# Gated two-branch convolution trunk with top-two routed experts and final normalization

A Trainium2 kernel in raw Bass, and a series of changes to it. Each change is traced through the code, then its result is given.

The kernel normalizes prompt and sample tokens, runs `GROUPS` of projection matmuls through a ring of six weight slots, and applies two gated causal convolutions with cached history. The tensor engine rotates the groups over banks 0 to 3 and the auxiliary transposes and small matmuls over banks 4 to 7, while the scalar and vector engines read the results and count them on `act_grp`, `dve_grp`, `act_aux` and `dve_aux`. A router then sorts tokens into items of 64 rows per expert, and a runtime loop over `items` gathers rows, runs gate, up and down projections, and stores each result through `y_half` to `y_rows` in DRAM. Indirect loads fetch two expert rows per token, which are weighted, added and normalized. Every order between engines and DMAs comes from hand-written semaphore counts.

## The inputs

The reference program's inputs, by name, type and shape:

~~~text
x_prompt: float32 [1, 256, 1024]
x_sample: float32 [8, 16, 1024]
cache_conv_a: float32 [1, 8, 2, 1024]
cache_conv_b: float32 [1, 8, 30, 1024]
norm1_g: float32 [1, 1024]
w_in: float32 [1, 1024, 7168]
gate_b: float32 [1, 2048]
conv_a_w: float32 [1, 3, 1024]
w_out_a: float32 [1, 1024, 1024]
conv_b_w: float32 [1, 31, 1024]
conv_b_b: float32 [1, 1024]
ln_b_g: float32 [1, 1024]
ln_b_b: float32 [1, 1024]
w_out_b: float32 [1, 1024, 1024]
b_out_b: float32 [1, 1024]
w_o: float32 [1, 1024, 1024]
norm2_g: float32 [1, 1024]
router_group_w: float32 [1, 1024, 4]
router_group_b: float32 [1, 4]
router_expert_w: float32 [1, 1024, 32]
router_expert_b: float32 [1, 32]
exp_w_gate: float32 [1, 32, 1024, 512]
exp_w_up: float32 [1, 32, 1024, 512]
exp_w_down: float32 [1, 32, 512, 1024]
final_norm_g: float32 [1024]
~~~

## The kernel

This version passes the check below. Parts that the changes do not touch are left out, as marked.

~~~python
from contextlib import ExitStack
import concourse.bass as bass
from concourse import mybir
F32 = mybir.dt.float32
I32 = mybir.dt.int32
U32 = mybir.dt.uint32
BF16 = mybir.dt.bfloat16
ALU = mybir.AluOpType
ACT = mybir.ActivationFunctionType
AX = mybir.AxisListType
P = 128
def trunk_program(nc, x_prompt, x_sample, cache_a, cache_b, norm1_g, w_in, gate_b, conv_a_w, w_out_a, conv_b_w,
                  conv_b_b, ln_b_g, ln_b_b, w_out_b, b_out_b, w_o, norm2_g, group_w, group_b, expert_w, expert_b,
                  w_gate, w_up, w_down, final_g, y_prompt, y_sample, new_a_prompt, new_a_sample, new_b_prompt,
                  new_b_sample):
    D = x_prompt.shape[2]
    NP = x_prompt.shape[1]
    NS, TS = x_sample.shape[0], x_sample.shape[1]
    N = NP + NS * TS
    NT = N // P
    KB = D // P
    KA_TAPS, KB_TAPS = conv_a_w.shape[1], conv_b_w.shape[1]
    HA, HB = KA_TAPS - 1, KB_TAPS - 1
    NE, DE = w_gate.shape[1], w_gate.shape[3]
    NG = group_w.shape[2]
    EPG = NE // NG
    HK = DE // P
    T = 64
    HALF = 512
    RING = 6
    MAX_ITEMS = NE + 2 * N // T
    R = NG + NE
    BIG = 1.0e30
    PA = HA + NP
    SA = HA + TS
    PB, SB = HB + NP, HB + TS
    WA, WB = PA + NS * SA, PB + NS * SB
    SECTION = {"B": 0, "C": 1, "H": 2, "GA": 3, "GB": 4, "gA": 5, "gB": 6}
    CHUNKS = [("GB", 0), ("GA", 0), ("GB", 1), ("GA", 1), ("C", 0), ("H", 0), ("C", 1), ("H", 1), ("B", 0),
              ("B", 1), ("Wa", 0), ("Wa", 1), ("gA", 0), ("gA", 1), ("gB", 0), ("gB", 1), ("Wb", 0), ("Wb", 1),
              ("Wo", 0), ("Wo", 1)]
    NCH = len(CHUNKS)
    GROUPS = []
# ... lines 44 to 46 left out
    BY_ACT = ("GB", "C", "Wa", "gA", "gB")
    CHUNK_END = [1 + max(i for i, x in enumerate(GROUPS) if x[2] == q) for q in range(NCH)]
    NBANK = 4
    def group(s, m):
        return [i for i, x in enumerate(GROUPS) if x[0] == s and x[1] == m][0]
    AUX = [("vec", 0, "dve")]
# ... lines 53 to 55 left out
    OUT_TILES = ["ap", "as", "bp", "bs0", "bs1"]
# ... lines 57 to 60 left out
    def aux(name, j=0):
        return AUX.index([a for a in AUX if a[0] == name and a[1] == j][0])
    V_N1, V_GATE, V_CA, V_CB = 0, 1, 3, 3 + KA_TAPS
    V_CBB = V_CB + KB_TAPS
    V_LNG, V_LNB, V_BO = V_CBB + 1, V_CBB + 2, V_CBB + 3
    NV = V_BO + 1
    y_rows = nc.dram_tensor("expert_rows", (MAX_ITEMS * T, D), F32, kind="Internal").ap()
    with ExitStack() as ctx:
        def sb(name, shape, dt=F32):
            return ctx.enter_context(nc.sbuf_tensor(name, shape, dt))
        def sem(name):
            return ctx.enter_context(nc.semaphore(name))
        bank = [ctx.enter_context(nc.psum_tensor(f"bank{i}", [P, 512], F32)) for i in range(8)]
# ... lines 74 to 97 left out
        def ua_new(m, tap):
            s = ua_k[:, m, PA:WA].rearrange("p (s n) -> p s n", s=NS)
            return ua_k[:, m, tap:tap + NP], s[:, :, tap:tap + TS]
        def ub_new(m, tap):
            s = ub_k[:, m, PB:WB].rearrange("p (s n) -> p s n", s=NS)
            return ub_k[:, m, tap:tap + NP], s[:, :, tap:tap + TS]
        def both(t):
            return t[:, 0:NP], t[:, NP:N].rearrange("p (s n) -> p s n", s=NS)
# ... lines 106 to 123 left out
        def scratch(n, rows=P):
            a = rt[0:rows, cols[0]:cols[0] + n]
            cols[0] += n
            return a
# ... lines 128 to 165 left out
        xe_ready = sem("xe_ready")
        gate_up_done = sem("gate_up_done")
        hid_turned = sem("hid_turned")
        hidT_ready = sem("hidT_ready")
        part_ready = [sem(f"part{i}_ready") for i in range(3)]
        rest_ready = sem("rest_ready")
        blank_zero = sem("blank_zero")
        sig_ready = sem("sig_ready")
        hid_ready = sem("hid_ready")
        down_done = sem("down_done")
        y_ready = sem("y_ready")
        y_stored = [sem(f"y_stored{i}") for i in range(2)]
        slots_ready = sem("slots_ready")
        all_stored = sem("all_stored")
        rows_in = [sem(f"rows_in{i}") for i in range(2 * NT)]
        final_ready = sem("final_ready")
        y_out = sem("y_out")
        def wait_group_read(eng, g):
            by_act = GROUPS[g][0] in BY_ACT
            n = sum((x[0] in BY_ACT) == by_act for x in GROUPS[:g + 1])
            eng.wait_ge(act_grp if by_act else dve_grp, n)
        def wait_aux_read(eng, a):
            n = sum(x[2] == AUX[a][2] for x in AUX[:a + 1])
            eng.wait_ge(act_aux if AUX[a][2] == "act" else dve_aux, n)
        def slot_fill(q):
            return q % RING, 16 * (q // RING + 1)
# ... lines 192 to 197 left out
        def wide(slot):
            return ring[slot][:, :].rearrange("p (k c) -> p k c", k=KB)
        def deep(slot):
            return ring[slot][:, :].rearrange("p (k c) -> p k c", k=HK)
# ... lines 202 to 223 left out
        OUT_ROWS = [HA, NS * HA, HB, NS // 2 * HB, NS // 2 * HB]
        nbs = new_b_sample.rearrange("l s h d -> (l s h) d")
        OUT_DST = [new_a_prompt.rearrange("l b h d -> (l b h) d"), new_a_sample.rearrange("l s h d -> (l s h) d"),
                   new_b_prompt.rearrange("l b h d -> (l b h) d"), nbs[0:NS // 2 * HB, :], nbs[NS // 2 * HB:, :]]
        ACT_AUX_NEW = sum(x[2] == "act" for x in AUX[:aux("mean")])
        WO_LAST = [[i for i, x in enumerate(GROUPS) if x == ("Wo", t, NCH - 1)][0] for t in range(NT)]
        XE = bank[0][:, 0:KB * T]
        G, U = bank[1][0:T, :], bank[1][T:2 * T, :]
        HT = bank[2][:, 0:HK * T]
        Y = bank[3]
        block = ctx.enter_context(nc.Block())
        @block.sync
        def _(sp):
            sp.dma_start(x_tok[:, 0:NP // P, :], x_prompt[0].rearrange("(i p) d -> p i d", p=P)).then_inc(x_in, 16)
            sp.dma_start(x_tok[:, NP // P, :], x_sample.rearrange("s t d -> (s t) d")).then_inc(x_in, 16)
            sp.wait_ge(vec_in, 16 * 8)
            for q, (s, half) in enumerate(CHUNKS):
                if q >= RING:
                    sp.wait_ge(grp_done, CHUNK_END[q - RING])
                src = w_sq[s][:, :, half * HALF:(half + 1) * HALF] if s in w_sq else \
                    w_in_k[:, :, SECTION[s] * D + half * HALF:SECTION[s] * D + (half + 1) * HALF]
                sp.dma_start(wide(q % RING), src).then_inc(weights_in[q % RING], 16)
            def expert_weights(e, par, first):
                for c in range(3):
                    q = NCH + 3 * par + c
                    if first:
                        sp.wait_ge(grp_done, CHUNK_END[q - RING])
                    else:
                        sp.wait_ge([gate_up_done, gate_up_done, down_done][c], last_item)
                    dst, src = (deep(q % RING), w_dn) if c == 2 else (wide(q % RING), w_gu[c])
                    sp.dma_start(dst, src[e, :, :, :] if first else
                                 src[bass.ds(e, 1), :, :, :].rearrange("e p k c -> p (e k) c"))\
                      .then_inc(weights_in[q % RING], 16)
            expert_weights(0, 0, True)
            expert_weights(1, 1, True)
            sp.wait_ge(tables_ready, 1)
            with sp.Fori(1, NE // 2) as pair:
                for par in range(2):
                    last_item = sp.value_load(table[0:1, bass.ds(pair * 2 + (NE + par - 1), 1)], min_val=1, max_val=MAX_ITEMS)
                    expert_weights(pair * 2 + par, par, False)
        @block.gpsimd
        def _(pool):
            pool.memset(ident[:], 0.0).then_inc(consts, 1)
            pool.memset(ones[:], 1.0).then_inc(consts, 1)
            pool.wait_ge(consts, 2)
# ... lines 269 to 274 left out
            pool.iota(down_rank, pattern=[[-1, NE]], base=NE, channel_multiplier=0,
                      allow_small_or_imprecise_dtypes=True).then_inc(consts, 1)
            pool.memset(ua_k[:, :, 0:HA], 0.0).then_inc(hist_zero, 1)
            pool.memset(ub_k[:, :, 0:HB], 0.0).then_inc(hist_zero, 1)
            for a in (aux("xT", KB - 2), aux("xT", KB - 1)):
                wait_aux_read(pool, a)
            pool.memset(n_tok[:, NT - 1, :], 0.0).then_inc(blank_zero, 1)
            wait_group_read(pool, group("GA", KB - 1))
            pool.wait_ge(blank_zero, 1)
            for h in range(2):
                pool.dma_start(
                    y_rows[NE * T:MAX_ITEMS * T, h * HALF:(h + 1) * HALF].rearrange("(a p) d -> p a d", p=P),
                    n_tok[:, NT - 1, 0:HALF].unsqueeze(1).to_broadcast([P, (MAX_ITEMS - NE) * T // P, HALF]))\
                    .then_inc(y_stored[h], 16)
            wait_group_read(pool, group("H", KB - 1))
            for m in range(KB):
                for src, first, last_col, h in ((ua_k[:, m, PA:WA], 0, SA, HA), (ub_k[:, m, PB:WB], NS * HA, SB, HB)):
                    pool.tensor_copy(tails[:, m, first:first + NS * h].rearrange("p (s n) -> p s n", s=NS),
                                     src.rearrange("p (s n) -> p s n", s=NS)[:, :, last_col - h:last_col])\
                        .then_inc(tails_ready, 1)
            for m in range(KB):
                wait_group_read(pool, group("Wa", m))
                wait_group_read(pool, group("gA", m))
                pool.tensor_tensor(merged[:, m, :], merged[:, m, :], tmp[:, m % 4, :], ALU.mult)\
                    .then_inc(gate_a_merged, 1)
            for m in range(KB):
                pool.wait_ge(gate_a_merged, m + 1)
                wait_group_read(pool, group("Wb", m))
                pool.tensor_tensor(merged[:, m, :], merged[:, m, :], cva[:, m, :], ALU.add).then_inc(gate_b_merged, 1)
            for i in range(NT):
                pool.wait_ge(part_ready[0], i + 1)
                pool.tensor_tensor(n_tok[:, i, :], n_tok[:, i, :], parts[0][:, i, :], ALU.subtract)\
                    .then_inc(rest_ready, 1)
            for i in range(NT):
                pool.wait_ge(part_ready[1], i + 1)
                pool.tensor_tensor(parts[2][:, i, :], n_tok[:, i, :], parts[1][:, i, :], ALU.subtract)\
                    .then_inc(part_ready[2], 1)
            pool.wait_ge(tables_ready, 1)
            for h in range(2):
                pool.wait_ge(y_stored[h], 16)
            items = pool.value_load(table[0:1, 2 * NE:2 * NE + 1], min_val=NE, max_val=MAX_ITEMS)
            with pool.Fori(0, items) as i:
                pool.wait_ge(y_ready, i + 1)
                for h in range(2):
                    pool.dma_start(y_rows[bass.ds(i * T, T), h * HALF:(h + 1) * HALF], y_half[h * T:(h + 1) * T, :])\
                        .then_inc(y_stored[h], 16)
            pool.wait_ge(slots_ready, 1)
            pool.wait_ge(all_stored, 1)
            for i in range(NT):
                for c in range(2):
                    pool.indirect_dma_start(
                        out=(rowsA if c == 0 else rowsB)[:, i, :], out_offset=None, in_=y_rows,
                        in_offset=bass.IndirectOffsetOnAxis(ap=slot_u32[c][:, i:i + 1], axis=0))\
                        .then_inc(rows_in[2 * i + c], 16)
        @block.scalar
        def _(act):
            rows = [(V_N1, norm1_g), (V_GATE, gate_b.rearrange("l (a d) -> (l a) d", d=D)),
                    (V_CA, conv_a_w.rearrange("l k d -> (l k) d")), (V_CB, conv_b_w.rearrange("l k d -> (l k) d")),
                    (V_CBB, conv_b_b), (V_LNG, ln_b_g), (V_LNB, ln_b_b), (V_BO, b_out_b)]
            for r, src in rows:
                act.dma_start(stage[r:r + src.shape[0], 0, :], src).then_inc(vec_in, 16)
            act.wait_ge(x_in, 32)
            for i in range(NT):
                act.activation(cva[:, :, :].rearrange("p k n -> p (k n)")[:, i * D:(i + 1) * D], x_tok[:, i, :],
                               ACT.Square, accum_out=small[:, i:i + 1]).then_inc(ssq_ready, 1)
            act.wait_ge(root_in, 1)
            act.activation(small[:, 8:8 + NT], small[:, 4:4 + NT], ACT.Sqrt).then_inc(root_out, 1)
            def read_aux(a):
                name, j, eng = AUX[a]
                if eng != "act":
                    return
                b = bank[4 + a % 4]
                act.wait_ge(aux_done, a + 1)
                if name == "xT":
                    act.wait_ge(dve_aux, 1)
                    act.activation(xT[:, j, :], b[:, 0:N], ACT.Copy, scale=vec[:, j, V_N1:V_N1 + 1])\
                       .then_inc(act_aux, 1)
                elif name == "cb":
                    t, mh = j // 2, j % 2
                    for m in range(4):
                        dst = ub_k[:, 4 * mh + m, PB:WB].rearrange("p (s n) -> p s n", s=NS)[
                            :, 4 * t:4 * t + 4, 0:HB]
                        src = b[:, m * 4 * HB:(m + 1) * 4 * HB].rearrange("p (s n) -> p s n", s=4)
                        last = act.activation(dst, src, ACT.Copy)
                    last.then_inc(act_aux, 1)
                elif name == "new":
                    t, half = j // 2, j % 2
                    n = OUT_ROWS[t]
                    if t < 2 and half == 0:
                        wait_aux_read(act, aux("ca"))
                    if t >= 2 and half == 0:
                        act.wait_ge(stage_out[t % 2], 16 * (t // 2))
                    act.activation(stage[0:n, t % 2, half * 512:(half + 1) * 512], b[0:n, :], ACT.Copy)\
                       .then_inc(act_aux, 1)
                    if half == 1:
                        wait_aux_read(act, a)
                        act.dma_start(OUT_DST[t], stage[0:n, t % 2, :]).then_inc(stage_out[t % 2], 16)
                elif name == "x2T":
                    act.activation(xT[:, j, :], b[:, 0:N], ACT.Copy).then_inc(act_aux, 1)
            for a in range(aux("ca")):
                read_aux(a)
            act.wait_ge(weights_in[1], 16)
            act.dma_start(stage[0:NS * HA, 1, :], cache_a.rearrange("l s h d -> (l s h) d")).then_inc(cache_in, 16)
            act.dma_start(cvb[0:NS // 2 * HB, :, :].rearrange("p k n -> p (k n)")[:, 0:2 * D].rearrange(
                "p (t d) -> p t d", t=2), cache_b.rearrange("l (t s) h d -> (l s h) t d", t=2))\
                .then_inc(cache_in, 16)
            for g, (s, m, q) in enumerate(GROUPS):
                if g == group("GB", 4):
                    for a in range(aux("ca"), aux("new", 0)):
                        read_aux(a)
                if s in BY_ACT:
                    act.wait_ge(grp_done, g + 1)
                    b = bank[g % NBANK][:, 0:N]
                    if s == "GB":
                        if m >= 4:
                            wait_group_read(act, group("GA", m - 4))
                        act.activation(tmp[:, m % 4, :], b, ACT.Sigmoid).then_inc(act_grp, 1)
                    elif s == "C":
                        wait_group_read(act, group("GA", m + 4) if m < 4 else group("H", m - 4))
                        act.activation(tmp[:, m % 4, :], b, ACT.Copy).then_inc(act_grp, 1)
                    elif s == "Wa":
                        if m == 0:
                            act.wait_ge(aux_done, aux("mean"))
                            for h in range(2):
                                act.wait_ge(y_stored[h], 16)
                        act.activation(merged[:, m, :], b, ACT.Copy).then_inc(act_grp, 1)
                    elif s == "gA":
                        if m < 4:
                            wait_group_read(act, group("H", m + 4))
                        else:
                            act.wait_ge(gate_a_merged, m - 3)
# ... lines 406 to 413 left out
                if g == group("gB", 3):
                    for k in range(KB):
                        act.wait_ge(centred, k + 1)
                        act.activation(sq[:, k, :], cvb[:, k, :], ACT.Square).then_inc(squared, 1)
            act.wait_ge(conv_b_ops, 2 * KB * KB_TAPS)
            act.wait_ge(act_aux, ACT_AUX_NEW)
            act.dma_start(g2, norm2_g.to_broadcast([P, D])).then_inc(g_in, 16)
            act.dma_start(gf, final_g.rearrange("(a d) -> a d", a=1).to_broadcast([P, D])).then_inc(g_in, 16)
            act.dma_start(rw[:, :, 0:NG], group_w.rearrange("l (k p) g -> p (l k) g", p=P)).then_inc(rw_in, 16)
            act.dma_start(rw[:, :, NG:R], expert_w.rearrange("l (k p) g -> p (l k) g", p=P)).then_inc(rw_in, 16)
            act.dma_start(rbias[:, 0:NG], group_b.to_broadcast([P, NG])).then_inc(rw_in, 16)
            act.dma_start(rbias[:, NG:R], expert_b.to_broadcast([P, NE])).then_inc(rw_in, 16)
            act.wait_ge(root_in, 2)
            act.activation(sq[:, 0, :], sq[:, 1, :], ACT.Sqrt).then_inc(root_out, 1)
# ... lines 428 to 431 left out
            for i in range(NT):
                wait_group_read(act, WO_LAST[i])
                if i:
                    act.wait_ge(ssq_ready, NT + i)
                act.activation(junk, x_tok[:, i, :], ACT.Square, accum_out=small[:, i:i + 1]).then_inc(ssq_ready, 1)
            act.wait_ge(root_in, 3)
            act.activation(small[:, 8:8 + NT], small[:, 4:4 + NT], ACT.Sqrt).then_inc(root_out, 1)
            for a in range(aux("x2T", 0), aux("logit")):
                read_aux(a)
            for i in range(NT):
                act.wait_ge(aux_done, aux("x2T", KB - 1) + 1)
                act.activation(parts[0][:, i, :], n_tok[:, i, :], ACT.Copy).then_inc(part_ready[0], 1)
            act.wait_ge(exp_in, 1)
            act.activation(gexp, gexp, ACT.Exp).then_inc(exp_out, 1)
            act.activation(dexp, dexp, ACT.Exp).then_inc(exp_out, 1)
            for i in range(NT):
                act.wait_ge(rest_ready, i + 1)
                act.activation(parts[1][:, i, :], n_tok[:, i, :], ACT.Copy).then_inc(part_ready[1], 1)
            act.wait_ge(tables_ready, 1)
            items = act.value_load(table[0:1, 2 * NE:2 * NE + 1], min_val=NE, max_val=MAX_ITEMS)
            xe_f = xe.rearrange("p k t -> p (k t)")
            act.wait_ge(gathered, 1)
            act.activation(xe_f, XE, ACT.Copy).then_inc(xe_ready, 1)
            with act.Fori(0, items) as i:
                act.wait_ge(gate_up_done, i + 1)
                act.activation(sig, G, ACT.Silu).then_inc(sig_ready, 1)
                act.wait_ge(hid_turned, i + 1)
                act.activation(hidT.rearrange("p k t -> p (k t)"), HT, ACT.Copy).then_inc(hidT_ready, 1)
                act.wait_ge(gathered, i + 2)
                act.activation(xe_f, XE, ACT.Copy).then_inc(xe_ready, 1)
            for i in range(NT):
                act.wait_ge(final_ready, i + 1)
                if i:
                    act.wait_ge(ssq_ready, 2 * NT + i)
                act.activation(junk, x_tok[:, i, :], ACT.Square, accum_out=small[:, 16 + i:17 + i]).then_inc(ssq_ready, 1)
            act.wait_ge(root_in, 4)
            act.activation(small[:, 24:24 + NT], small[:, 20:20 + NT], ACT.Sqrt).then_inc(root_out, 1)
            for i in range(NT):
                act.wait_ge(normed, 2 * NT + i + 1)
                dst = y_prompt[0, i * P:(i + 1) * P, :] if i < NP // P else y_sample.rearrange("s t d -> (s t) d")
                act.dma_start(dst, n_tok[:, i, :]).then_inc(y_out, 16)
            act.wait_ge(y_out, 16 * NT)
            act.wait_ge(stage_out[0], 48)
            act.wait_ge(stage_out[1], 32)
        @block.vector
        def _(dve):
            chain = [0]
            def link(ins):
                chain[0] += 1
                ins.then_inc(dve_chain, 1)
                dve.wait_ge(dve_chain, chain[0])
            def rms_scale(n_ssq, n_root, src, mid, root, inv):
                dve.wait_ge(ssq_ready, n_ssq)
                dve.tensor_scalar(mid, src, 1.0 / D, 1e-6, ALU.mult, ALU.add).then_inc(root_in, 1)
                dve.wait_ge(root_out, n_root)
                link(dve.reciprocal(inv, root))
            rms_scale(NT, 1, small[:, 0:NT], small[:, 4:4 + NT], small[:, 8:8 + NT], small[:, 12:12 + NT])
            for i in range(NT):
                dve.tensor_scalar(n_tok[:, i, :], x_tok[:, i, :], small[:, 12 + i:13 + i], None, ALU.mult)\
                   .then_inc(normed, 1)
            def read_aux(a):
                name, j, eng = AUX[a]
                if eng != "dve":
                    return
                b = bank[4 + a % 4]
                dve.wait_ge(aux_done, a + 1)
                if name == "vec":
                    dve.tensor_copy(vec[:, :, :].rearrange("p k v -> p (k v)"), b[:, 0:KB * NV]).then_inc(dve_aux, 1)
                elif name == "xT":
                    dve.wait_ge(dve_aux, 1)
                    dve.tensor_scalar(xT[:, j, :], b[:, 0:N], vec[:, j, V_N1:V_N1 + 1], None, ALU.mult)\
                       .then_inc(dve_aux, 1)
                elif name == "ca":
                    for m in range(KB):
                        dst = ua_k[:, m, PA:WA].rearrange("p (s n) -> p s n", s=NS)[:, :, 0:HA]
                        src = b[:, m * NS * HA:(m + 1) * NS * HA].rearrange("p (s n) -> p s n", s=NS)
                        last = dve.tensor_copy(dst, src)
                    last.then_inc(dve_aux, 1)
                elif name == "x2T":
                    dve.tensor_copy(xT[:, j, :], b[:, 0:N]).then_inc(dve_aux, 1)
            for a in range(aux("ca")):
                read_aux(a)
            conv_b_at = {}
            ops = [0]
            def conv_b(half, tap):
                for m in range(4 * half, 4 * half + 4):
                    w = vec[:, m, V_CB + tap:V_CB + tap + 1]
                    for part, (src, dst) in enumerate(zip(ub_new(m, tap), both(cvb[:, m, :]))):
                        if tap == 0:
                            ins = dve.tensor_scalar(dst, src, w, vec[:, m, V_CBB:V_CBB + 1], ALU.mult, ALU.add)
                        else:
                            dve.wait_ge(conv_b_ops, conv_b_at[m, part])
                            ins = dve.scalar_tensor_tensor(dst, src, w, dst, ALU.mult, ALU.add)
                        ins.then_inc(conv_b_ops, 1)
                        ops[0] += 1
                        conv_b_at[m, part] = ops[0]
            a_ops = [0]
            def conv_a(m):
                for tap in range(KA_TAPS):
                    w = vec[:, m, V_CA + tap:V_CA + tap + 1]
                    for part, (src, dst) in enumerate(zip(ua_new(m, tap), both(cva[:, m, :]))):
                        if tap == 0:
                            ins = dve.tensor_scalar(dst, src, w, None, ALU.mult)
                        else:
                            dve.wait_ge(conv_a_ops, a_ops[0] - 1)
                            ins = dve.scalar_tensor_tensor(dst, src, w, dst, ALU.mult, ALU.add)
                        ins.then_inc(conv_a_ops, 1)
                        a_ops[0] += 1
            taps = [(0, k) for k in range(KB_TAPS)] + [(1, k) for k in range(KB_TAPS)]
            for g, (s, m, q) in enumerate(GROUPS):
                if s not in BY_ACT:
                    dve.wait_ge(grp_done, g + 1)
                    b = bank[g % NBANK]
                    if s == "GA":
                        wait_group_read(dve, group("GB", m))
                        for src, t, dst in zip(both(b[:, 0:N]), both(tmp[:, m % 4, :]), ub_new(m, HB)):
                            last = dve.tensor_tensor(dst, src, t, ALU.mult)
                        last.then_inc(dve_grp, 1)
                    elif s == "H":
                        wait_group_read(dve, group("C", m))
                        for src, t, dst in zip(both(b[:, 0:N]), both(tmp[:, m % 4, :]), ua_new(m, HA)):
                            last = dve.tensor_tensor(dst, src, t, ALU.mult)
# ... lines 554 to 559 left out
                    elif s == "Wb":
                        wait_group_read(dve, group("gB", m))
                        dve.scalar_tensor_tensor(cva[:, m, :], b[:, 0:N], vec[:, m, V_BO:V_BO + 1], cva[:, m, :],
                                                 ALU.add, ALU.mult).then_inc(dve_grp, 1)
                    else:
                        half = q - (NCH - 2)
                        xs = x_tok[:, m, half * 512:(half + 1) * 512]
                        dve.tensor_tensor(xs, b[:, :], xs, ALU.add).then_inc(dve_grp, 1)
                if g == group("GA", 3):
                    wait_group_read(dve, g)
                    read_aux(aux("ca"))
                    dve.wait_ge(hist_zero, 2)
                    for j in range(4):
                        wait_aux_read(dve, aux("cb", j))
                    wait_aux_read(dve, aux("ca"))
                if g == group("GA", 7):
                    wait_group_read(dve, g)
                if g >= group("GB", 4) and taps:
                    for _ in range(2):
                        if taps and (taps[0][0] == 0 or g >= group("GA", 7)):
                            conv_b(*taps.pop(0))
                if g == group("Wa", KB - 1):
                    assert not taps
                    a = aux("mean")
# ... lines 584 to 588 left out
                    dve.wait_ge(centred, KB)
                    dve.tensor_copy(small[:, 40:41], small[:, 12:13]).then_inc(dve_aux, 1)
                if g == group("gB", KB - 1):
                    a = aux("var")
                    dve.wait_ge(aux_done, a + 1)
                    dve.tensor_scalar(sq[:, 1, :], bank[4 + a % 4][:, 0:N], 1.0 / D, 1e-5, ALU.mult, ALU.add).then_inc(dve_aux, 1)
                    wait_aux_read(dve, a)
                    dve.tensor_copy(small[:, 41:42], small[:, 12:13]).then_inc(root_in, 1)
                    dve.wait_ge(root_out, 2)
                    link(dve.reciprocal(sq[:, 2, :], sq[:, 0, :]))
                    for k in range(KB):
                        dve.tensor_tensor(cvb[:, k, :], cvb[:, k, :], sq[:, 2, :], ALU.mult).then_inc(scaled, 1)
            rms_scale(2 * NT, 3, small[:, 0:NT], small[:, 4:4 + NT], small[:, 8:8 + NT], small[:, 12:12 + NT])
            dve.wait_ge(g_in, 32)
# ... lines 603 to 610 left out
            link(dve.tensor_tensor(lg, bank[4 + a % 4][:, 0:NT * R].rearrange("p (i r) -> p i r", i=NT),
                                   rbias.unsqueeze(1).to_broadcast([P, NT, R]), ALU.add))
            dve.tensor_copy(small[:, 42:43], small[:, 12:13]).then_inc(dve_aux, 1)
            def spread(col, n):
                return col.unsqueeze(2).to_broadcast([P, NT, n])
            def first_max(values, n, best, hot_out, ta):
                link(dve.tensor_reduce(best, values, AX.X, ALU.max))
                link(dve.tensor_tensor(ta, values, spread(best, n), ALU.is_equal))
                link(dve.tensor_tensor(ta, ta, down_rank[:, 0:n].unsqueeze(1).to_broadcast([P, NT, n]), ALU.mult))
                link(dve.tensor_reduce(psum_g, ta, AX.X, ALU.max))
                link(dve.tensor_tensor(hot_out, ta, spread(psum_g, n), ALU.is_equal))
# ... lines 622 to 652 left out
            link(dve.tensor_copy(t0, b[:, 0:NT * NE].rearrange("p (i e) -> p i e", i=NT)))
            dve.tensor_copy(small[:, 43:44], small[:, 12:13]).then_inc(dve_aux, 1)
            a = aux("table")
            b = bank[4 + a % 4]
# ... lines 657 to 660 left out
            for c in range(2):
# ... lines 662 to 664 left out
                link(dve.tensor_copy(slot_u32[c], slot_f[c]))
            dve.tensor_copy(small[:, 44:45], small[:, 12:13]).then_inc(slots_ready, 1)
            def pick_tokens():
                for i in range(NT):
                    dve.tensor_scalar(pick[:, i, :], iota[:, :], slot_rem[:, 0, i:i + 1], None, ALU.is_equal)\
                       .then_inc(pick_half, 1)
                for i in range(NT):
                    dve.wait_ge(pick_half, pick_base + i + 1)
                    last = dve.scalar_tensor_tensor(pick[:, i, :], iota[:, :], slot_rem[:, 1, i:i + 1],
                                                    pick[:, i, :], ALU.is_equal, ALU.add)
                last.then_inc(picked, 1)
                dve.wait_ge(picked, pick_n + 1)
                dve.tensor_scalar(slot_rem, slot_rem, -float(T), None, ALU.add).then_inc(rem_ready, 1)
                dve.wait_ge(rem_ready, pick_n + 1)
# ... lines 679 to 682 left out
            pick_tokens()
            dve.wait_ge(gathered, 1)
            pick_base, pick_n = NT, 1
            pick_tokens()
            with dve.Fori(0, items) as i:
                dve.wait_ge(sig_ready, i + 1)
                dve.tensor_tensor(hid, U, sig, ALU.mult).then_inc(hid_ready, 1)
                dve.wait_ge(gathered, i + 2)
                pick_base, pick_n = NT * i + 2 * NT, i + 2
                pick_tokens()
                dve.wait_ge(down_done, i + 1)
                for h in range(2):
                    dve.wait_ge(y_stored[h], 16 * i + 16)
                dve.tensor_copy(y_half, Y[:, :]).then_inc(y_ready, 1)
            for h in range(2):
                dve.wait_ge(y_stored[h], 16 * items + 16)
            dve.tensor_copy(small[:, 45:46], small[:, 12:13]).then_inc(all_stored, 1)
            for i in range(NT):
                for c in range(2):
                    dve.wait_ge(rows_in[2 * i + c], 16)
                    rows = (rowsA if c == 0 else rowsB)[:, i, :]
                    ins = dve.scalar_tensor_tensor(x_tok[:, i, :], rows, coef[c][:, i:i + 1], x_tok[:, i, :],
                                                   ALU.mult, ALU.add)
# ... lines 706 to 714 left out
        def _(pe):
            def start_aux(a):
                if a >= 4:
                    wait_aux_read(pe, a - 4)
                return bank[4 + a % 4]
            def end_aux(ins):
                ins.then_inc(aux_done, 1)
            pe.wait_ge(consts, 6)
            pe.wait_ge(vec_in, 16 * 8)
            b = start_aux(aux("vec"))
            for m in range(KB):
                last = pe.transpose(b[:, m * NV:(m + 1) * NV], stage[0:NV, 0, m * P:(m + 1) * P], ident[0:NV, 0:NV])
            end_aux(last)
            for k in range(KB):
                b = start_aux(aux("xT", k))
                for i in range(NT):
                    pe.wait_ge(normed, i + 1)
                    last = pe.transpose(b[:, i * P:(i + 1) * P], n_tok[:, i, k * P:(k + 1) * P], ident[:, :])
                end_aux(last)
            def cached_rows():
                pe.wait_ge(cache_in, 32)
                b = start_aux(aux("ca"))
                n = NS * HA
                for m in range(KB):
                    last = pe.transpose(b[:, m * n:(m + 1) * n], stage[0:n, 1, m * P:(m + 1) * P], ident[0:n, 0:n])
                end_aux(last)
                n = NS // 2 * HB
                cache_rows = cvb[:, :, :].rearrange("p k n -> p (k n)")[:, 0:2 * D].rearrange("p (t d) -> p t d", t=2)
                for j in range(4):
                    b = start_aux(aux("cb", j))
                    for m in range(4):
                        c0 = (4 * (j % 2) + m) * P
                        last = pe.transpose(b[:, m * n:(m + 1) * n], cache_rows[0:n, j // 2, c0:c0 + P], ident[0:n, 0:n])
                    end_aux(last)
            def new_rows(t, m):
                if t == 0:
                    return ua_k[:, m, PA - HA:PA]
                if t == 1:
                    return tails[:, m, 0:NS * HA]
                if t == 2:
                    return ub_k[:, m, PB - HB:PB]
                n = NS // 2 * HB
                return tails[:, m, NS * HA + (t - 3) * n:NS * HA + (t - 2) * n]
            for a in (aux("xT", KB - 1), aux("xT", KB - 2)):
                wait_aux_read(pe, a)
            for g, (s, m, q) in enumerate(GROUPS):
                if g == group("GB", 4):
                    cached_rows()
                slot, filled = slot_fill(q)
                pe.wait_ge(weights_in[slot], filled)
                if g >= NBANK:
                    wait_group_read(pe, g - NBANK)
                b = bank[g % NBANK]
                if s == "Wo":
# ... lines 769 to 772 left out
                else:
                    if s == "Wa" and m == 0:
                        wait_group_read(pe, group("B", KB - 1))
                    if s == "Wb" and m == 0:
                        pe.wait_ge(v_ready, KB)
# ... lines 778 to 834 left out
            end_aux(pe.matmul(b[:, 2 * NE + 1:3 * NE + 1], ntile_b, before[0:NE, 0:NE], start=True, stop=True))
            def gather(blocks):
                for k in blocks:
                    for c in range(3):
                        for i in range(NT):
                            last = pe.matmul(XE[:, k * T:(k + 1) * T], parts[c][:, i, k * P:(k + 1) * P],
                                             pick[:, i, :], start=(c == 0 and i == 0), stop=(c == 2 and i == NT - 1))
                if KB - 1 in blocks:
                    last.then_inc(gathered, 1)
            pe.wait_ge(picked, 1)
            for part in part_ready:
                pe.wait_ge(part, NT)
            wait_group_read(pe, len(GROUPS) - 1)
            gather(range(KB))
            def item(i, slots, filled):
                pe.wait_ge(xe_ready, i + 1)
                pe.wait_ge(weights_in[slots[0]], filled[0])
                pe.wait_ge(weights_in[slots[1]], filled[1])
                for k in range(KB):
                    for dst, slot in ((G, slots[0]), (U, slots[1])):
                        last = pe.matmul(dst, xe[:, k, :], wide(slot)[:, k, :], start=(k == 0), stop=(k == KB - 1))
                last.then_inc(gate_up_done, 1)
                pe.wait_ge(picked, i + 2)
                gather(range(KB // 2 - 1))
                pe.wait_ge(hid_ready, i + 1)
                gather([KB // 2 - 1])
                for k in range(HK):
                    last = pe.transpose(HT[:, k * T:(k + 1) * T], hid[:, k * P:(k + 1) * P], ident[0:T, 0:T])
                last.then_inc(hid_turned, 1)
                gather(range(KB // 2, KB))
                pe.wait_ge(hidT_ready, i + 1)
                pe.wait_ge(weights_in[slots[2]], filled[2])
                for k in range(HK):
                    for h in range(2):
                        last = pe.matmul(Y[h * T:(h + 1) * T, :], hidT[:, k, :],
                                         deep(slots[2])[:, k, h * HALF:(h + 1) * HALF],
                                         start=(k == 0), stop=(k == HK - 1))
                last.then_inc(down_done, 1)
# ... lines 873 to 883 left out
_INS = ["x_prompt", "x_sample", "cache_conv_a", "cache_conv_b", "norm1_g", "w_in", "gate_b", "conv_a_w", "w_out_a",
# ... lines 885 to 887 left out
def kernel(**inputs):
# ... lines 889 to 893 left out
    for name in _INS:
        a = np.ascontiguousarray(inputs[name])
        arrays[f"in_{name}"] = a
        args.append(nc.dram_tensor(f"in_{name}", a.shape, mybir.dt.from_np(a.dtype), kind="ExternalInput").ap())
    xp, xs, ca, cb = (inputs[n].shape for n in _INS[:4])
    outs = [xp, xs, (ca[0], xp[0]) + tuple(ca[2:]), ca, (cb[0], xp[0]) + tuple(cb[2:]), cb]
    for i, shape in enumerate(outs):
        args.append(nc.dram_tensor(f"out_{i}", tuple(shape), F32, kind="ExternalOutput").ap())
# ... lines 902 to 905 left out
~~~

## The check

Each version is built for the chip and then run in the instruction-level simulator with its race detector on. The run must end, and the outputs must be finite and agree with the reference within bounds. A version can fail by a data race (a PSUM bank conflict among them), a semaphore race, a deadlock, NaN or inf, wrong values, a read of memory that it has not written, or a refusal by the build. The simulator fills memory that was never written with NaN and refuses most reads of bytes that still belong to an earlier tile.

## Change 1, to the kernel above

~~~diff
--- before.py
+++ after.py
@@ -333,6 +333,10 @@
                     (V_CBB, conv_b_b), (V_LNG, ln_b_g), (V_LNB, ln_b_b), (V_BO, b_out_b)]
             for r, src in rows:
                 act.dma_start(stage[r:r + src.shape[0], 0, :], src).then_inc(vec_in, 16)
+            act.dma_start(stage[0:NS * HA, 1, :], cache_a.rearrange("l s h d -> (l s h) d")).then_inc(cache_in, 16)
+            act.dma_start(cvb[0:NS // 2 * HB, :, :].rearrange("p k n -> p (k n)")[:, 0:2 * D].rearrange(
+                "p (t d) -> p t d", t=2), cache_b.rearrange("l (t s) h d -> (l s h) t d", t=2))\
+                .then_inc(cache_in, 16)
             act.wait_ge(x_in, 32)
             for i in range(NT):
                 act.activation(cva[:, :, :].rearrange("p k n -> p (k n)")[:, i * D:(i + 1) * D], x_tok[:, i, :],
@@ -371,17 +375,9 @@
                         act.dma_start(OUT_DST[t], stage[0:n, t % 2, :]).then_inc(stage_out[t % 2], 16)
                 elif name == "x2T":
                     act.activation(xT[:, j, :], b[:, 0:N], ACT.Copy).then_inc(act_aux, 1)
-            for a in range(aux("ca")):
+            for a in range(aux("new", 0)):
                 read_aux(a)
-            act.wait_ge(weights_in[1], 16)
-            act.dma_start(stage[0:NS * HA, 1, :], cache_a.rearrange("l s h d -> (l s h) d")).then_inc(cache_in, 16)
-            act.dma_start(cvb[0:NS // 2 * HB, :, :].rearrange("p k n -> p (k n)")[:, 0:2 * D].rearrange(
-                "p (t d) -> p t d", t=2), cache_b.rearrange("l (t s) h d -> (l s h) t d", t=2))\
-                .then_inc(cache_in, 16)
             for g, (s, m, q) in enumerate(GROUPS):
-                if g == group("GB", 4):
-                    for a in range(aux("ca"), aux("new", 0)):
-                        read_aux(a)
                 if s in BY_ACT:
                     act.wait_ge(grp_done, g + 1)
                     b = bank[g % NBANK][:, 0:N]
~~~

The scalar queue now issues both cache loads right after the `vec_in` loads, without waiting on `weights_in[1]`, and reads all `cb` transposes before its `GROUPS` loop. Two things are to be checked: whether `stage[:, 1]` and `cvb` are free to be written that early, and whether the tensor engine can reach `cached_rows()` at `group("GB", 4)` while the scalar engine waits on `aux_done`.

The `vec_in` loads write index 0 of `stage`, and the `vec` transposes read `stage[0:NV, 0, ...]`; the cache load writes index 1. The `Square` pass writes `cva`, and the first printed compute writer of `cvb` is `conv_b`, called inside the vector engine's `GROUPS` loop. Both destinations are free that early.

The tensor engine still calls `cached_rows()` at `group("GB", 4)`. `CHUNKS` opens with GB half 0, GA half 0 and GB half 1, four column blocks each, so that is g = 8. At g = 4 it first meets `wait_group_read(pe, g - NBANK)`, which for GB 0 means `act_grp` >= 1.

The scalar engine raises `act_grp` only inside its `GROUPS` loop. Ahead of that loop it now reads `cb` 0, and `act.wait_ge(aux_done, a + 1)` asks for 11: `vec`, eight `xT`, `ca`, `cb` 0. Nine have ended; the tenth and eleventh come from `cached_rows()`. So `aux_done` stays at 9 and `act_grp` at 0, each engine waiting for the other. The kernel deadlocks.

Verdict: it deadlocks.

Result: the version deadlocked.

~~~text
DeadlockException: Deadlock detected!
simulate(): machine quiescent with 49 timeline(s) still parked — deadlock:
  core 0 I-180: parked on SemWait { wait: SyncWait { sync_type: semaphore, id: 119, ant_name: Some("dve_grp"), wait_mode: sem_ge_imm, wait_value: Some(8), wait_reg: None }, receive_overhead_ns: 8 }
  core 0 I-2221: parked on DeviceAcquire { device: Engine { engine: PE, component: WAIT_STAGE }, role: OTHER, parts: DeviceParts { mask: 65535, mode: 0 } }
  core 0 I-2221: parked on SemWait { wait: SyncWait { sync_type: semaphore, id: 118, ant_name: Some("act_grp"), wait_mode: sem_ge_imm, wait_value: Some(1), wait_reg: None }, receive_overhead_ns: 29 }
  core 0 I-2222: parked on DeviceAcquire { device: Engine { engine: PE, component: WAIT_STAGE }, role: OTHER, parts: DeviceParts { mask: 65535, mode: 0 } }
[cut]
~~~

## Change 2, to the kernel above

~~~diff
--- before.py
+++ after.py
@@ -692,10 +692,10 @@
                 pick_tokens()
                 dve.wait_ge(down_done, i + 1)
                 for h in range(2):
-                    dve.wait_ge(y_stored[h], 16 * i + 16)
+                    dve.wait_ge(y_stored[h], 16 * i)
                 dve.tensor_copy(y_half, Y[:, :]).then_inc(y_ready, 1)
             for h in range(2):
-                dve.wait_ge(y_stored[h], 16 * items + 16)
+                dve.wait_ge(y_stored[h], 16 * items)
             dve.tensor_copy(small[:, 45:46], small[:, 12:13]).then_inc(all_stored, 1)
             for i in range(NT):
                 for c in range(2):
~~~

The vector engine's waits on `y_stored[h]` drop by 16, both in the item loop and after it. Two things are to be checked: whether `16 * i`, with the blank-row stores also counted in `y_stored`, shows that the previous item's store has finished reading `y_half`, and whether `16 * items` shows that every store to `y_rows` has landed before `all_stored` is raised.

Each `y_stored[h]` receives 16 from its blank-row store, and the pool waits for that 16 before its item loop. The store of item k then lifts it to 16 * (k + 2): item 0 takes it from 16 to 32. In iteration 1 the vector engine now waits for `16 * i`, which is 16. The blank-row store alone has met that. `down_done` comes from the tensor engine, which waits for no store, so nothing else holds the vector engine back. `dve.tensor_copy(y_half, Y[:, :])` can therefore overwrite `y_half` while item 0's DMA is still reading it. `items` has `min_val=NE`, and experts 0 and 1 are both loaded, so iteration 1 runs. This is a data race on `y_half`, and a chip could store mixed rows.

The wait after the loop has the same shortfall. `16 * items` is reached by the blank store and `items - 1` item stores, so `all_stored` can rise while the last store to `y_rows` is in flight and the indirect loads start. That second fault lies behind the loop; the overwrite in iteration 1 comes first.

Verdict: it fails with a data race.

Result: the version failed with a data race.

~~~text
RaceCondition: Single-core race (core 0)
WRITE(stage) without proper synchronization with prior op READ(stage) that updates y_stored0 to 32, but this WRITE only waited on y_stored0 >= 16. The prior op is SDMA packets on SWDGE queue 0 (qPoolDynamic) engines 0,1,2,3,4,5,6,7,8,9,10,11,12,13,14,15 (#2 on engine 0).
Prior Instruction I-286 :  PL DMACopy out=[dt.float32@expert_rows_set:R[Pool_tmp_284][[1024, 64], [1, 512]], R64[Pool_bcreg1_lo:Pool_bcreg1_hi]] in=[dt.float32@stage_set:[[2048, 64], [1, 512]], R64[Pool_bcreg1_lo:Pool_bcreg1_hi]] queue=qPoolDynamic mode=Copy oob_is_err=True cce_op=AluOpType.bypass single_packet=False ant_dge_precooked=False  update:S[y_stored0]+=16
[cut]
~~~

## Change 3, to the kernel above

~~~diff
--- before.py
+++ after.py
@@ -169,6 +169,7 @@
         hidT_ready = sem("hidT_ready")
         part_ready = [sem(f"part{i}_ready") for i in range(3)]
         rest_ready = sem("rest_ready")
+        blank_ready = sem("blank_ready")
         blank_zero = sem("blank_zero")
         sig_ready = sem("sig_ready")
         hid_ready = sem("hid_ready")
@@ -281,11 +282,9 @@
             pool.memset(n_tok[:, NT - 1, :], 0.0).then_inc(blank_zero, 1)
             wait_group_read(pool, group("GA", KB - 1))
             pool.wait_ge(blank_zero, 1)
-            for h in range(2):
-                pool.dma_start(
-                    y_rows[NE * T:MAX_ITEMS * T, h * HALF:(h + 1) * HALF].rearrange("(a p) d -> p a d", p=P),
-                    n_tok[:, NT - 1, 0:HALF].unsqueeze(1).to_broadcast([P, (MAX_ITEMS - NE) * T // P, HALF]))\
-                    .then_inc(y_stored[h], 16)
+            pool.dma_start(y_rows[NE * T:MAX_ITEMS * T, :].rearrange("(a p) d -> p a d", p=P),
+                           n_tok[:, NT - 1, :].unsqueeze(1).to_broadcast([P, (MAX_ITEMS - NE) * T // P, D]))\
+                .then_inc(blank_ready, 16)
             wait_group_read(pool, group("H", KB - 1))
             for m in range(KB):
                 for src, first, last_col, h in ((ua_k[:, m, PA:WA], 0, SA, HA), (ub_k[:, m, PB:WB], NS * HA, SB, HB)):
@@ -310,8 +309,7 @@
                 pool.tensor_tensor(parts[2][:, i, :], n_tok[:, i, :], parts[1][:, i, :], ALU.subtract)\
                     .then_inc(part_ready[2], 1)
             pool.wait_ge(tables_ready, 1)
-            for h in range(2):
-                pool.wait_ge(y_stored[h], 16)
+            pool.wait_ge(blank_ready, 16)
             items = pool.value_load(table[0:1, 2 * NE:2 * NE + 1], min_val=NE, max_val=MAX_ITEMS)
             with pool.Fori(0, items) as i:
                 pool.wait_ge(y_ready, i + 1)
@@ -395,8 +393,7 @@
                     elif s == "Wa":
                         if m == 0:
                             act.wait_ge(aux_done, aux("mean"))
-                            for h in range(2):
-                                act.wait_ge(y_stored[h], 16)
+                            act.wait_ge(blank_ready, 16)
                         act.activation(merged[:, m, :], b, ACT.Copy).then_inc(act_grp, 1)
                     elif s == "gA":
                         if m < 4:
@@ -454,6 +451,7 @@
             act.activation(xe_f, XE, ACT.Copy).then_inc(xe_ready, 1)
             with act.Fori(0, items) as i:
                 act.wait_ge(gate_up_done, i + 1)
+                act.wait_ge(hid_ready, i)
                 act.activation(sig, G, ACT.Silu).then_inc(sig_ready, 1)
                 act.wait_ge(hid_turned, i + 1)
                 act.activation(hidT.rearrange("p k t -> p (k t)"), HT, ACT.Copy).then_inc(hidT_ready, 1)
@@ -686,16 +684,17 @@
             pick_tokens()
             with dve.Fori(0, items) as i:
                 dve.wait_ge(sig_ready, i + 1)
+                dve.wait_ge(hid_turned, i)
                 dve.tensor_tensor(hid, U, sig, ALU.mult).then_inc(hid_ready, 1)
                 dve.wait_ge(gathered, i + 2)
                 pick_base, pick_n = NT * i + 2 * NT, i + 2
                 pick_tokens()
                 dve.wait_ge(down_done, i + 1)
                 for h in range(2):
-                    dve.wait_ge(y_stored[h], 16 * i + 16)
+                    dve.wait_ge(y_stored[h], 16 * i)
                 dve.tensor_copy(y_half, Y[:, :]).then_inc(y_ready, 1)
             for h in range(2):
-                dve.wait_ge(y_stored[h], 16 * items + 16)
+                dve.wait_ge(y_stored[h], 16 * items)
             dve.tensor_copy(small[:, 45:46], small[:, 12:13]).then_inc(all_stored, 1)
             for i in range(NT):
                 for c in range(2):
@@ -848,6 +847,7 @@
             gather(range(KB))
             def item(i, slots, filled):
                 pe.wait_ge(xe_ready, i + 1)
+                pe.wait_ge(hid_ready, i)
                 pe.wait_ge(weights_in[slots[0]], filled[0])
                 pe.wait_ge(weights_in[slots[1]], filled[1])
                 for k in range(KB):
@@ -863,6 +863,7 @@
                 last.then_inc(hid_turned, 1)
                 gather(range(KB // 2, KB))
                 pe.wait_ge(hidT_ready, i + 1)
+                pe.wait_ge(y_ready, i)
                 pe.wait_ge(weights_in[slots[2]], filled[2])
                 for k in range(HK):
                     for h in range(2):
~~~

The blank-row stores become one DMA counted on `blank_ready`, the vector engine's `y_stored` thresholds drop by 16, and waits on `hid_ready`, `hid_turned` and `y_ready` are added. Two things are to be checked: whether `16 * i` and `16 * items` cover every earlier store from `y_half`, and whether the added waits in `item` and the loops can always be met by the preceding iteration.

The blank rows go out as one DMA that counts on `blank_ready`, so `y_stored[h]` counts item stores alone, 16 each. The pool issues item k's stores after `y_ready` k + 1, which the vector engine raises by copying item k into `y_half`. Before the copy of iteration i at most i stores per half can have been issued, and `16 * i` means that all of them are complete; no later store can fill the count. After the loop `16 * items` covers every item store. The pool itself waits for `blank_ready` 16 before the loop, so the blank rows have landed too.

Each added wait asks for a count from the preceding iteration. `hid_ready` i is raised by the vector engine's iteration i - 1, which needs `sig_ready` i from the scalar engine's iteration i - 1. `hid_turned` i comes from `item(i - 1)`, after its own wait for `hid_ready` i. `y_ready` i needs `gathered` i + 1 and `down_done` i, both raised in `item(i - 1)`, and a `y_stored` count of `16 * (i - 1)` from earlier items. At i = 0 all the added thresholds are 0, so no circle closes.

Verdict: it passes the check.

Result: the version passed the check.

## Change 4, on top of change 3

~~~diff
--- before.py
+++ after.py
@@ -177,7 +177,6 @@
         y_ready = sem("y_ready")
         y_stored = [sem(f"y_stored{i}") for i in range(2)]
         slots_ready = sem("slots_ready")
-        all_stored = sem("all_stored")
         rows_in = [sem(f"rows_in{i}") for i in range(2 * NT)]
         final_ready = sem("final_ready")
         y_out = sem("y_out")
@@ -237,7 +236,6 @@
         def _(sp):
             sp.dma_start(x_tok[:, 0:NP // P, :], x_prompt[0].rearrange("(i p) d -> p i d", p=P)).then_inc(x_in, 16)
             sp.dma_start(x_tok[:, NP // P, :], x_sample.rearrange("s t d -> (s t) d")).then_inc(x_in, 16)
-            sp.wait_ge(vec_in, 16 * 8)
             for q, (s, half) in enumerate(CHUNKS):
                 if q >= RING:
                     sp.wait_ge(grp_done, CHUNK_END[q - RING])
@@ -316,8 +314,10 @@
                 for h in range(2):
                     pool.dma_start(y_rows[bass.ds(i * T, T), h * HALF:(h + 1) * HALF], y_half[h * T:(h + 1) * T, :])\
                         .then_inc(y_stored[h], 16)
+            for h in range(2):
+                pool.wait_ge(y_stored[h], 16 * items)
+            pool.nop()
             pool.wait_ge(slots_ready, 1)
-            pool.wait_ge(all_stored, 1)
             for i in range(NT):
                 for c in range(2):
                     pool.indirect_dma_start(
@@ -507,8 +507,12 @@
                     last.then_inc(dve_aux, 1)
                 elif name == "x2T":
                     dve.tensor_copy(xT[:, j, :], b[:, 0:N]).then_inc(dve_aux, 1)
-            for a in range(aux("ca")):
+            for a in range(aux("new", 0)):
                 read_aux(a)
+            dve.wait_ge(hist_zero, 2)
+            for j in range(4):
+                wait_aux_read(dve, aux("cb", j))
+            wait_aux_read(dve, aux("ca"))
             conv_b_at = {}
             ops = [0]
             def conv_b(half, tap):
@@ -565,11 +569,6 @@
                         dve.tensor_tensor(xs, b[:, :], xs, ALU.add).then_inc(dve_grp, 1)
                 if g == group("GA", 3):
                     wait_group_read(dve, g)
-                    read_aux(aux("ca"))
-                    dve.wait_ge(hist_zero, 2)
-                    for j in range(4):
-                        wait_aux_read(dve, aux("cb", j))
-                    wait_aux_read(dve, aux("ca"))
                 if g == group("GA", 7):
                     wait_group_read(dve, g)
                 if g >= group("GB", 4) and taps:
@@ -693,9 +692,6 @@
                 for h in range(2):
                     dve.wait_ge(y_stored[h], 16 * i)
                 dve.tensor_copy(y_half, Y[:, :]).then_inc(y_ready, 1)
-            for h in range(2):
-                dve.wait_ge(y_stored[h], 16 * items)
-            dve.tensor_copy(small[:, 45:46], small[:, 12:13]).then_inc(all_stored, 1)
             for i in range(NT):
                 for c in range(2):
                     dve.wait_ge(rows_in[2 * i + c], 16)
@@ -730,21 +726,20 @@
                     pe.wait_ge(normed, i + 1)
                     last = pe.transpose(b[:, i * P:(i + 1) * P], n_tok[:, i, k * P:(k + 1) * P], ident[:, :])
                 end_aux(last)
-            def cached_rows():
-                pe.wait_ge(cache_in, 32)
-                b = start_aux(aux("ca"))
-                n = NS * HA
-                for m in range(KB):
-                    last = pe.transpose(b[:, m * n:(m + 1) * n], stage[0:n, 1, m * P:(m + 1) * P], ident[0:n, 0:n])
+            pe.wait_ge(cache_in, 32)
+            b = start_aux(aux("ca"))
+            n = NS * HA
+            for m in range(KB):
+                last = pe.transpose(b[:, m * n:(m + 1) * n], stage[0:n, 1, m * P:(m + 1) * P], ident[0:n, 0:n])
+            end_aux(last)
+            n = NS // 2 * HB
+            cache_rows = cvb[:, :, :].rearrange("p k n -> p (k n)")[:, 0:2 * D].rearrange("p (t d) -> p t d", t=2)
+            for j in range(4):
+                b = start_aux(aux("cb", j))
+                for m in range(4):
+                    c0 = (4 * (j % 2) + m) * P
+                    last = pe.transpose(b[:, m * n:(m + 1) * n], cache_rows[0:n, j // 2, c0:c0 + P], ident[0:n, 0:n])
                 end_aux(last)
-                n = NS // 2 * HB
-                cache_rows = cvb[:, :, :].rearrange("p k n -> p (k n)")[:, 0:2 * D].rearrange("p (t d) -> p t d", t=2)
-                for j in range(4):
-                    b = start_aux(aux("cb", j))
-                    for m in range(4):
-                        c0 = (4 * (j % 2) + m) * P
-                        last = pe.transpose(b[:, m * n:(m + 1) * n], cache_rows[0:n, j // 2, c0:c0 + P], ident[0:n, 0:n])
-                    end_aux(last)
             def new_rows(t, m):
                 if t == 0:
                     return ua_k[:, m, PA - HA:PA]
@@ -757,8 +752,6 @@
             for a in (aux("xT", KB - 1), aux("xT", KB - 2)):
                 wait_aux_read(pe, a)
             for g, (s, m, q) in enumerate(GROUPS):
-                if g == group("GB", 4):
-                    cached_rows()
                 slot, filled = slot_fill(q)
                 pe.wait_ge(weights_in[slot], filled)
                 if g >= NBANK:
@@ -855,9 +848,9 @@
                         last = pe.matmul(dst, xe[:, k, :], wide(slot)[:, k, :], start=(k == 0), stop=(k == KB - 1))
                 last.then_inc(gate_up_done, 1)
                 pe.wait_ge(picked, i + 2)
-                gather(range(KB // 2 - 1))
+                gather(range(KB // 2))
                 pe.wait_ge(hid_ready, i + 1)
-                gather([KB // 2 - 1])
+                pe.nop()
                 for k in range(HK):
                     last = pe.transpose(HT[:, k * T:(k + 1) * T], hid[:, k * P:(k + 1) * P], ident[0:T, 0:T])
                 last.then_inc(hid_turned, 1)
~~~

Cache transposes and the vector engine's waits for them move ahead of the `GROUPS` loops, pool waits on `y_stored` replace `all_stored`, and a `vec_in` wait and gather order change. Two things are to be checked: whether the vector engine's early `cb` waits can be met while the scalar engine reads `cb` at `group("GB", 4)`, and whether all `y_rows` stores land before the indirect reads.

The tensor engine now transposes `ca` and `cb` before its loop. `start_aux` makes `ca` and `cb` 0 to 2 wait for aux 5 to 8, all `xT`, read ahead of both `GROUPS` loops. `cb` 3 waits for `ca`, which the vector engine reads ahead of its own `cb` waits. So `aux_done` reaches 14 without any group. Groups 0 to 3 then run, the scalar engine reads GB 0 to 3 without a GA wait, and at `group("GB", 4)` it copies `cb` before waiting for `grp_done` 9. The vector engine's waits are met with `dve_grp` at 0.

`y_stored[h]` counts item stores only, 16 each, so the pool's own wait for `16 * items` per half means every item store has landed; it waited for `blank_ready` 16 before the loop. The indirect loads follow these waits on the same queue.

Of the rest, the tensor engine has its own `vec_in` wait before reading `stage`, so the sync engine's wait guarded no printed read. Gathering block `KB // 2 - 1` earlier still follows `xe_ready` i + 1 and `picked` i + 2.

Verdict: it passes the check.

Result: the version passed the check.

## Change 5, on top of change 4

~~~diff
--- before.py
+++ after.py
@@ -331,6 +331,10 @@
                     (V_CBB, conv_b_b), (V_LNG, ln_b_g), (V_LNB, ln_b_b), (V_BO, b_out_b)]
             for r, src in rows:
                 act.dma_start(stage[r:r + src.shape[0], 0, :], src).then_inc(vec_in, 16)
+            act.dma_start(stage[0:NS * HA, 1, :], cache_a.rearrange("l s h d -> (l s h) d")).then_inc(cache_in, 16)
+            act.dma_start(cvb[0:NS // 2 * HB, :, :].rearrange("p k n -> p (k n)")[:, 0:2 * D].rearrange(
+                "p (t d) -> p t d", t=2), cache_b.rearrange("l (t s) h d -> (l s h) t d", t=2))\
+                .then_inc(cache_in, 16)
             act.wait_ge(x_in, 32)
             for i in range(NT):
                 act.activation(cva[:, :, :].rearrange("p k n -> p (k n)")[:, i * D:(i + 1) * D], x_tok[:, i, :],
@@ -369,17 +373,9 @@
                         act.dma_start(OUT_DST[t], stage[0:n, t % 2, :]).then_inc(stage_out[t % 2], 16)
                 elif name == "x2T":
                     act.activation(xT[:, j, :], b[:, 0:N], ACT.Copy).then_inc(act_aux, 1)
-            for a in range(aux("ca")):
+            for a in range(aux("new", 0)):
                 read_aux(a)
-            act.wait_ge(weights_in[1], 16)
-            act.dma_start(stage[0:NS * HA, 1, :], cache_a.rearrange("l s h d -> (l s h) d")).then_inc(cache_in, 16)
-            act.dma_start(cvb[0:NS // 2 * HB, :, :].rearrange("p k n -> p (k n)")[:, 0:2 * D].rearrange(
-                "p (t d) -> p t d", t=2), cache_b.rearrange("l (t s) h d -> (l s h) t d", t=2))\
-                .then_inc(cache_in, 16)
             for g, (s, m, q) in enumerate(GROUPS):
-                if g == group("GB", 4):
-                    for a in range(aux("ca"), aux("new", 0)):
-                        read_aux(a)
                 if s in BY_ACT:
                     act.wait_ge(grp_done, g + 1)
                     b = bank[g % NBANK][:, 0:N]
@@ -840,7 +836,6 @@
             gather(range(KB))
             def item(i, slots, filled):
                 pe.wait_ge(xe_ready, i + 1)
-                pe.wait_ge(hid_ready, i)
                 pe.wait_ge(weights_in[slots[0]], filled[0])
                 pe.wait_ge(weights_in[slots[1]], filled[1])
                 for k in range(KB):
@@ -848,15 +843,14 @@
                         last = pe.matmul(dst, xe[:, k, :], wide(slot)[:, k, :], start=(k == 0), stop=(k == KB - 1))
                 last.then_inc(gate_up_done, 1)
                 pe.wait_ge(picked, i + 2)
-                gather(range(KB // 2))
+                gather(range(KB // 2 - 1))
                 pe.wait_ge(hid_ready, i + 1)
-                pe.nop()
+                gather([KB // 2 - 1])
                 for k in range(HK):
                     last = pe.transpose(HT[:, k * T:(k + 1) * T], hid[:, k * P:(k + 1) * P], ident[0:T, 0:T])
                 last.then_inc(hid_turned, 1)
                 gather(range(KB // 2, KB))
                 pe.wait_ge(hidT_ready, i + 1)
-                pe.wait_ge(y_ready, i)
                 pe.wait_ge(weights_in[slots[2]], filled[2])
                 for k in range(HK):
                     for h in range(2):
~~~

Cache loads move up to follow the `vec_in` loads, the scalar engine reads `cb` before its `GROUPS` loop, and `item` loses its `hid_ready` (`i`) and `y_ready` waits and `pe.nop()`. Two things are to be checked: whether the remaining waits order the reads of `U` and `Y` before their next matmuls, and whether every `cb` transpose can finish before any `act_grp` increment.

`U` is read by the vector engine's `hid` product of iteration i - 1, which raises `hid_ready` i on completion. `item(i - 1)` waits for that count before its transposes, and the gate and up matmuls of `item(i)` follow in program order. The removed `hid_ready` wait repeated this. `Y` is read by the copy that ends iteration i - 1. The down matmuls of `item(i)` come after `pe.wait_ge(hid_ready, i + 1)`, raised by the `hid` product of iteration i, which stands behind that copy on the vector queue. The PSUM page of the Trainium skill calls that queue strict FIFO, so `Y` has been read first.

The cache loads are issued with no wait before them, into `stage[:, 1]` and `cvb`, which no printed line uses that early, and two loads give `cache_in` exactly 32. The tensor engine's `ca` and `cb` transposes stand before its `GROUPS` loop. They wait for `xT` reads, aux 5 to 8, and `cb` 3 for `ca`, read by the vector engine ahead of its loop. None needs `act_grp`, so `aux_done` reaches 14, the scalar engine copies `cb`, and then it enters its groups.

Verdict: it passes the check.

Result: the version passed the check.
